# A change to a kernel

A Trainium2 kernel in raw Bass. Each change is traced through the code before it is run; then its result is given, and at the end why.

## The inputs

From the reference program:

~~~python
D_MODEL = 1024
BATCH = 1
SEQ = 256
DEPTH = 2
CHUNK = 64
HEAD_DIM = 64
SB_HEADS = 4
SB_WIDTH = SB_HEADS * HEAD_DIM
SB_BLOCK = 128
POOL_WINDOWS = (2, 4, 8, 16)
N_POOL_GROUPS = len(POOL_WINDOWS)
POOL_GROUP = 64
POOL_WIDTH = N_POOL_GROUPS * POOL_GROUP
SW_Q_HEADS = 8
SW_KV_HEADS = 2
SW_GROUP = SW_Q_HEADS // SW_KV_HEADS
SW_WINDOW = 128
SW_WINDOW_CHUNKS = SW_WINDOW // CHUNK
SW_Q_WIDTH = SW_Q_HEADS * HEAD_DIM
SW_KV_WIDTH = SW_KV_HEADS * HEAD_DIM
ROPE_THETA = 10000.0
IN_SPLITS = (SB_WIDTH, SB_WIDTH, SB_WIDTH, POOL_WIDTH, SW_Q_WIDTH, SW_KV_WIDTH, SW_KV_WIDTH)
IN_COLS = sum(IN_SPLITS)
SPLIT_POINTS = tuple(int(v) for v in np.cumsum(IN_SPLITS)[:-1])
N_BRANCH = 3
D_FF = 2816
N_EXPERTS = 8
TOP_K = 2
D_FF_EXPERT = 3584
MOE_BLOCK = 256
N_DENSE = (DEPTH + 1) // 2
N_MOE = DEPTH // 2
LN_EPS = 1e-5
DEEPNORM_ALPHA = (2 * DEPTH) ** 0.25
DEEPNORM_BETA = (8 * DEPTH) ** -0.25
kernel_name = 'hybrid_streaming_sb_pool_swa_moe_trunk'
~~~

The reference program's inputs, by name, type and shape:

~~~text
x: float32 [1, 256, 1024]
c: float32 [1, 1024]
w_mod_mix: float32 [2, 1024, 3072]
b_mod_mix: float32 [2, 3072]
w_in: float32 [2, 1024, 1792]
w_pool: float32 [2, 4, 64, 64]
pool_scale: float32 [2, 256]
sinks: float32 [2, 8]
w_gate: float32 [2, 1024, 3072]
w_branch_a: float32 [2, 256, 1024]
w_branch_b: float32 [2, 256, 1024]
w_branch_c: float32 [2, 512, 1024]
w_out: float32 [2, 1024, 1024]
ln_mix_g: float32 [2, 1024]
ln_mix_b: float32 [2, 1024]
w_mod_ffn: float32 [2, 1024, 3072]
b_mod_ffn: float32 [2, 3072]
ffn_w1: float32 [1, 1024, 2816]
ffn_w3: float32 [1, 1024, 2816]
ffn_w2: float32 [1, 2816, 1024]
w_router: float32 [1, 1024, 8]
b_router: float32 [1, 8]
exp_w1: float32 [1, 8, 1024, 3584]
exp_w3: float32 [1, 8, 1024, 3584]
exp_w2: float32 [1, 8, 3584, 1024]
ln_ffn_g: float32 [2, 1024]
ln_ffn_b: float32 [2, 1024]
~~~

## The kernel

This version passes the check below. Parts that the changes do not touch are left out, as marked.

~~~python
from contextlib import ExitStack
import numpy as np
import concourse.bass as bass
from concourse import mybir
F32 = mybir.dt.float32
F32R = mybir.dt.float32r
I32 = mybir.dt.int32
ALU = mybir.AluOpType
ACT = mybir.ActivationFunctionType
AX_X = mybir.AxisListType.X
P = 128
D = 1024
KD = D // P
SEQ = 256
TT = SEQ // P
# ... lines 16 to 22 left out
D_FF, D_FFE, EXPERTS = 2816, 3584, 8
# ... lines 24 to 27 left out
BANK = 512
# ... lines 29 to 63 left out
RING, SPLIT = 6, 3
# ... lines 65 to 80 left out
def ffn_stream(width, mods):
    panels = [min(BANK, width - n) for n in range(0, width, BANK)]
# ... lines 83 to 97 left out
        self.pieces = pieces
# ... lines 99 to 105 left out
        self.landed, self.n_split, self.n = landed, n, len(pieces)
# ... lines 107 to 109 left out
DENSE_PANELS, _dense = ffn_stream(D_FF, True)
# ... lines 111 to 114 left out
NP = len(EXPERT_PANELS)
# ... lines 116 to 119 left out
PANEL_PIECES = 6
# ... lines 121 to 124 left out
HW1, HW3 = 4, 5
# ... lines 126 to 132 left out
    def __init__(self, eng, sem, base=0):
        self.eng, self.sem, self.base, self.n = eng, sem, base, 0
# ... lines 135 to 138 left out
def trunk(nc, I, consts, out):
    with ExitStack() as ctx:
        def sb(name, shape, dt=F32, scope=ctx):
            return scope.enter_context(nc.sbuf_tensor(name, shape, dt))
        def sem(name):
            return ctx.enter_context(nc.semaphore(name))
# ... lines 145 to 148 left out
        hbuf = sb("hbuf", [P, TT, D])
# ... lines 150 to 180 left out
        soft = hbuf[:, :, :].rearrange("p t d -> p (t d)")[:, 0:1536]
        yT = hbuf[:, :, :].rearrange("p t d -> p (t d)").rearrange("p (k q) -> p k q", k=KD)
        ffn = ExitStack()
        h_hi = sb("h_hi", [P, TT, D], F32R, scope=ffn)
        h_lo = sb("h_lo", [P, TT, D], F32R, scope=ffn)
        yacc = sb("yacc", [P, TT, D], scope=ffn)
# ... lines 187 to 189 left out
        gT_hi = sb("gT_hi", [P, 2, 4, P], F32R, scope=ffn)
        gT_lo = sb("gT_lo", [P, 2, 4, P], F32R, scope=ffn)
# ... lines 192 to 195 left out
        w_rt_lo = sb("w_rt_lo", [P, KD, EXPERTS], F32R, scope=ffn)
        zeros = sb("zeros", [P, BANK], F32R, scope=ffn)
        rt = sb("rt", [P, 8, TT, EXPERTS], scope=ffn)
        rs = sb("rs", [P, 8, TT, 1], scope=ffn)
        posm = sb("posm", [P, TT, EXPERTS + 1], scope=ffn)
# ... lines 201 to 206 stand in the diff
        tri = cst[:, C_TRI:C_TRI + P]
        iota = cst[:, C_IOTA:C_IOTA + SEQ]
        sw_mask = cst[:, C_SWM:C_SWM + P]
        raw_loaded = [sem(f"raw_loaded{i}") for i in range(RING)]
        piece_used = sem("piece_used")
        split_hi = sem("split_hi")
        split_used = sem("split_used")
# ... lines 214 to 218 left out
        acc_free, acc_zero, yacc_zero = sem("acc_free"), sem("acc_zero"), sem("yacc_zero")
        zeros_set = sem("zeros_set")
        c_ready = sem("c_ready")
        out_stored = sem("out_stored")
        var_ready, std_ready = sem("var_ready"), sem("std_ready")
# ... lines 224 to 230 stand in the diff
        suffix_sent, logw_ready, expw_ready, w_ready = sem("suffix_sent"), sem("logw_ready"), sem("expw_ready"), sem("w_ready")
        ya_sent, ya_ready = sem("ya_sent"), sem("ya_ready")
        rope_ready, cT_sent, cT_ready = sem("rope_ready"), sem("cT_sent"), sem("cT_ready")
        pool_sent, pooled_ready, yb_sent, yb_ready = sem("pool_sent"), sem("pooled_ready"), sem("yb_sent"), sem("yb_ready")
        sc_sent, sc_ready, exp_ready, prob_ready = sem("sc_sent"), sem("sc_ready"), sem("exp_ready"), sem("prob_ready")
        pT_sent, pT_ready, yc_sent, yc_ready = sem("pT_sent"), sem("pT_ready"), sem("yc_sent"), sem("yc_ready")
        v_ready, gate_ready = sem("v_ready"), sem("gate_ready")
        branch_read, out_sent, y_sent = sem("branch_read"), sem("out_sent"), sem("y_sent")
        yT_hi_ready, yT_lo_ready = sem("yT_hi_ready"), sem("yT_lo_ready")
        merged_ready, mT_sent, mT_hi_ready, mT_lo_ready = sem("merged_ready"), sem("mT_sent"), sem("mT_hi_ready"), sem("mT_lo_ready")
# ... lines 241 to 258 left out
        def bank(b, n=BANK):
            return ps[:, b, 0:n]
        @block.sync
        def _(sp):
            sp.sem_inc(piece_used, RING)
            sp.sem_inc(split_used, SPLIT)
# ... lines 265 to 318 left out
            for t in range(TT):
                sp.wait_ge(x_ready, 2 * DEPTH + 1 + t)
# ... lines 321 to 323 left out
        def _(gp):
# ... lines 325 to 336 left out
            for layer in range(DEPTH):
# ... lines 338 to 346 left out
                gp.sem_inc(acc_free, 1)
# ... lines 348 to 351 left out
                if layer < 1:
                    gp.wait_ge(gate_sent, 2)
                    fresh_acc(I["b_mod_mix"][1:2, :], 2)
                    gp.wait_ge(x_ready, 2)
                    ln_rows(I["ln_ffn_g"][0], I["ln_ffn_b"][0])
                else:
                    gp.wait_ge(x_ready, 4)
# ... lines 359 to 364 left out
        def _(act):
            A = nc.scalar.activation
            def round_piece(stretch, i, load_base, split_base):
                j = stretch.split_no[i]
                act.wait_ge(raw_loaded[i % RING], load_base[i % RING] + stretch.loads[i])
                act.wait_ge(split_used, split_base + j + 1)
                nc.scalar.copy(w_hi[:, j % SPLIT, :], w_raw[:, i % RING, :]).then_inc(split_hi, 1)
            def stream(stretch, load_base, split_base, after):
                for i, piece in enumerate(stretch.pieces):
                    if piece[0] == "mod" or i < SPLIT:
                        continue
                    j = stretch.split_no[i]
                    after(j - SPLIT)
                    round_piece(stretch, i, load_base, split_base)
                for j in range(stretch.n_split - SPLIT, stretch.n_split):
                    after(j)
            def root(n, t):
                act.wait_ge(var_ready, n)
                A(std[:, t:t + 1], veps[:, t:t + 1], ACT.Sqrt).then_inc(std_ready, 1)
            def one_plus_scale(sub, free):
                act.wait_ge(mod_sent, sub + 1)
                for c in range(2):
                    ins = A(bank(free + 2 + c), bank(free + 2 + c), ACT.Identity, bias=1.0)
                ins.then_inc(scale_ready, 1)
            def one_plus_gate(sub, held):
                act.wait_ge(gate_sent, sub + 1)
                for c in range(2):
                    ins = A(gate1[:, c * BANK:(c + 1) * BANK], bank(held + 2 + c), ACT.Identity, bias=1.0)
                ins.then_inc(gate1_ready, 1)
            def round_h(sub, t, held):
                for c in range(2):
                    act.wait_ge(hT_sent, sub * 4 + 2 * t + c + 1)
# ... lines 397 to 412 stand in the diff
            for t in range(TT):
                root(t + 1, t)
            one_plus_scale(0, 4)
            round_h(0, 0, 0)
            round_piece(MIX, 0, MOD0.landed, 0)
            round_piece(MIX, 1, MOD0.landed, 0)
            round_piece(MIX, 2, MOD0.landed, 0)
            one_plus_gate(0, 0)
            round_h(0, 1, 0)
            for layer in range(DEPTH):
                sbase = layer * LAYER_SPLITS
                chain = Chain(act, act_mix, layer * ACT_MIX_STEPS)
                def used(j):
                    act.wait_ge(split_used, sbase + j + 1 + SPLIT)
# ... lines 427 to 430 left out
                def probs_T(t):
                    act.wait_ge(pT_sent, layer * 2 + t + 1)
                    A(probT[:, :, :], ps[:, 4:6, :].rearrange("p b (i q) -> p (b i) q", q=P), ACT.Copy).then_inc(pT_ready, 1)
                def yc_out(t):
                    act.wait_ge(yc_sent, layer * 2 + t + 1)
                    A(yT[:, 4:8, t * P:(t + 1) * P], bank(6).rearrange("p (i q) -> p i q", q=P), ACT.Copy).then_inc(yc_ready, 1)
                def after(j):
                    if j in (1, 3, 5):
                        used(j)
                        n = j // 2
                        for t in range(TT):
                            A(proj[:, t, n * BANK:(n + 1) * BANK], bank(2 * t + n % 2), ACT.Copy).then_inc(proj_ready, 1)
# ... lines 443 to 447 left out
                    if j == 5:
                        act.wait_ge(z_sent, layer + 1)
                        A(z[:, 0:1024], ps[:, 4:6, :].rearrange("p b q -> p (b q)"), ACT.Copy)
                        A(z[:, 1024:1536].rearrange("p (b q) -> p b q", b=2), ps[:, 6:8, 0:256], ACT.Copy).then_inc(z_ready, 1)
                        act.wait_ge(z_ready, layer + 1)
                        chain.step(A(soft, z[:, :], ACT.Abs))
                    if j == 6:
                        used(j)
                        for t in range(TT):
# ... lines 457 to 459 left out
                            A(proj[:, t, VC:PROJ], bank(2 * t + 1)[:, P:2 * P], ACT.Copy).then_inc(proj_ready, 1)
# ... lines 461 to 466 left out
                    if j == 11:
# ... lines 468 to 472 left out
                        A(yT[:, 0:2, :], bank(7).rearrange("p (k q) -> p k q", k=2), ACT.Copy).then_inc(ya_ready, 1)
                    if j == 12:
                        act.wait_ge(pool_sent, layer + 1)
                        A(proj[:, :, QA:KA], bank(7).rearrange("p (k q) -> p k q", k=2), ACT.Copy).then_inc(pooled_ready, 1)
                        A(v_even[0:HD, :], proj[0:HD, 1, VC:PROJ], ACT.Copy)
                        A(v_even[HD:P, :], proj[HD:P, 0, VC:PROJ], ACT.Copy).then_inc(v_ready, 1)
# ... lines 479 to 494 left out
                    if j >= 8 and j % 2 == 0 and j <= 18:
                        used(j)
                        g = (j - 8) // 2
                        for t in range(TT):
                            A(gates[:, t, g * BANK:(g + 1) * BANK], bank(2 * t + g % 2), ACT.Sigmoid).then_inc(gate_ready, 1)
                    if j == 17:
# ... lines 501 to 503 left out
                        A(actT_hi[:, 0:4, :], yT[:, 0:4, :], ACT.Copy).then_inc(yT_hi_ready, 1)
                    if j == 19:
                        act.wait_ge(yc_ready, layer * 2 + 2)
                        A(actT_hi[:, 4:8, :], yT[:, 4:8, :], ACT.Copy).then_inc(yT_hi_ready, 1)
                    if j == 22:
                        merged_T(0)
                    if j == 23:
                        merged_T(1)
                def merged_T(n):
                    act.wait_ge(mT_sent, layer * 2 + n + 1)
                    A(actT_hi[:, 4 * n:4 * n + 4, :].rearrange("p k (t q) -> p t k q", t=TT),
                      ps[:, 2 - 2 * n:4 - 2 * n, :].rearrange("p t (k q) -> p t k q", k=4), ACT.Copy).then_inc(mT_hi_ready, 1)
                layer_loads = [MIX.landed[s] + DENSE.landed[s] for s in range(RING)]
                stream(MIX, [layer * layer_loads[s] + MOD0.landed[s] for s in range(RING)], sbase, after)
                assert chain.n == ACT_MIX_STEPS, chain.n
                norms(layer * 2 + 1, layer * 8 + 2, 0, 4,
                      lambda i: round_piece(DENSE, i, [layer * layer_loads[s] + MOD0.landed[s] + MIX.landed[s] for s in range(RING)],
                                            sbase + MIX.n_split))
                def panel_events(stretch, panels, split_base, panel0, blocks):
                    first_b = {stretch.split_no[i]: p[1] for i, p in enumerate(stretch.pieces) if p[0] == "B" and p[2] == 0}
                    last = {(p[0], p[1]): stretch.split_no[i] for i, p in enumerate(stretch.pieces) if p[0] != "mod"}
                    last = {v: k for k, v in last.items()}
                    last_turn = stretch.split_no[stretch.pieces.index(("C", len(panels) - 2, last_turn_after(panels)))]
                    def gT_part(p):
# ... lines 528 to 534 stand in the diff
                        if kind == "A":
                            act.wait_ge(split_used, split_base + j + 1 + SPLIT)
                            if p:
                                act.wait_ge(gated_ready, panel0 + p)
                            w = panels[p]
                            for b in range(blocks):
                                ins = A(silu[:, b, 0:w], ps[:, HW1 + 2 * b, 0:w], ACT.Silu)
# ... lines 542 to 544 left out
                        if j == last_turn:
                            gT_part(len(panels) - 1)
                    return after
                if layer < 1:
                    stream(DENSE, [MOD0.landed[s] + MIX.landed[s] for s in range(RING)], MIX.n_split,
                           panel_events(DENSE, DENSE_PANELS, MIX.n_split, 0, 2))
                    norms(2, 6, 4, 0, lambda i: round_piece(MIX, i, [layer_loads[s] + MOD0.landed[s] for s in range(RING)], LAYER_SPLITS))
                else:
                    act.wait_ge(rt_loaded, 32)
                    A(w_rt_hi[:, :, :], w_rt[:, :, :], ACT.Copy).then_inc(rt_hi, 1)
                    for t in range(TT):
                        ins = A(h_hi[:, t, :], hbuf[:, t, :], ACT.Copy)
                    ins.then_inc(hh_ready, 1)
                    act.wait_ge(logitsT_sent, 1)
                    A(place[0:EXPERTS, 0, :], ps[0:EXPERTS, ROUTE, 0:SEQ], ACT.Copy).then_inc(logitsT_ready, 1)
# ... lines 560 to 565 left out
                    def gathered_rows(b, n):
                        act.wait_ge(gathered_hi[b], n)
                        A(actT_hi[:, :, b * P:(b + 1) * P],
                          ps[:, 4:6, :].rearrange("p c (k q) -> p (c k) q", q=P), ACT.Copy).then_inc(xg_hi_ready[b], 1)
                    gathered_rows(0, 1)
                    with nc.Fori(0, EXPERTS, engines=[act.engine], hint_back_edge=True, head_slot={act.engine: 0}) as e:
                        count = act.value_load(counts_i[0:1, bass.ds(e, 1)], min_val=0, max_val=SEQ)
                        def expert(blocks, packed=False, few=False):
                            whole = 1 if packed else blocks
                            def round_at(i, loads, done):
                                act.wait_ge(raw_loaded[i % RING], loads + (moe_loads[i % RING] + (i // RING + 1) * 16))
                                act.wait_ge(split_used, done + i + 1)
                                nc.scalar.copy(w_hi[:, i % SPLIT, :], w_raw[:, i % RING, :]).then_inc(split_hi, 1)
                            def gate_of(a_last, done, panel, fold_no, first=False):
                                act.wait_ge(split_used, done + (a_last + 1 + SPLIT))
                                if not first:
                                    act.wait_ge(gated_ready, panel)
                                if packed:
                                    A(fold[:, 0, :], ps[HALF_P:P, HW1 + 2, :], ACT.Copy).then_inc(fold_copied, 1)
# ... lines 585 to 590 left out
                            def fold_up(b_last, done):
                                act.wait_ge(split_used, done + (b_last + 1 + SPLIT))
                                A(fold[:, 1, :], ps[HALF_P:P, HW3 + 2, :], ACT.Copy).then_inc(fold_copied, 1)
# ... lines 594 to 599 left out
                            def places():
# ... lines 601 to 607 left out
                                else:
                                    act.sem_inc(place_copied, 1)
# ... lines 610 to 614 left out
                            else:
                                act.sem_inc(xg_hi_ready[1], 1)
                            if not packed:
                                act.sem_inc(fold_copied, FOLDS)
# ... lines 619 to 641 left out
                            ahead = (NP - 2) * PANEL_PIECES
# ... lines 643 to 646 left out
                            def tail(last):
# ... lines 648 to 651 left out
                                act.wait_ge(split_used, done0 + (EXPERT.n_split + SPLIT))
# ... lines 653 to 675 left out
        def _(dve):
            TS, TTn, STT, RED = nc.vector.tensor_scalar, nc.vector.tensor_tensor, nc.vector.scalar_tensor_tensor, nc.vector.tensor_reduce
            def rest_of_piece(stretch, i, split_base):
                j = stretch.split_no[i]
                dve.wait_ge(split_hi, split_base + j + 1)
                TTn(w_lo[:, j % SPLIT, :], w_raw[:, i % RING, :], w_hi[:, j % SPLIT, :].bitcast(F32),
                    ALU.subtract).then_inc(piece_used, 1)
            def mod_piece(stretch, i, load_base, piece_base, step_base, acc_no):
# ... lines 684 to 690 left out
                dve.wait_ge(raw_loaded[i % RING], load_base[i % RING] + stretch.loads[i])
# ... lines 692 to 717 left out
            def statistics(chain, src, t):
                for c in range(2):
                    ins = nc.vector.bn_stats(stats[:, t, c, :], src[:, t, c * BANK:(c + 1) * BANK])
                chain.step(ins)
                nc.vector.memset(veps[:, t:t + 1], 0.0)
                chain.step(nc.vector.bn_aggr(mv[:, t, :], stats[:, t, :, :].rearrange("p c s -> p (c s)")))
                TS(veps[:, t:t + 1], mv[:, t, 1:2], EPS, None, ALU.add).then_inc(var_ready, 1)
# ... lines 725 to 727 left out
            def halves(t):
                return [hbuf[:, t, c * BANK:(c + 1) * BANK] for c in range(2)]
            def residual(chain, f, t):
                for c, part in enumerate(halves(t)):
                    ins = TTn(part, f(t, c), gate1[:, c * BANK:(c + 1) * BANK], ALU.mult)
                chain.step(ins)
                for c, part in enumerate(halves(t)):
                    ins = STT(part, x[:, t, c * BANK:(c + 1) * BANK], ALPHA, part, ALU.mult, ALU.add)
                chain.step(ins)
            def layer_norm(chain, t):
                chain.step(STT(hbuf[:, t, :], hbuf[:, t, :], mv[:, t, 0:1], lnrow[:, 0, :], ALU.subtract, ALU.mult))
                return STT(x[:, t, :], hbuf[:, t, :], rstd[:, t:t + 1], lnrow[:, 1, :], ALU.mult, ALU.add)
            def modulate(chain, t, free):
                for c, part in enumerate(halves(t)):
                    ins = STT(part, x[:, t, c * BANK:(c + 1) * BANK], mv[:, t, 0:1], bank(free + 2 + c), ALU.subtract, ALU.mult)
                chain.step(ins)
                for c, part in enumerate(halves(t)):
                    STT(part, part, rstd[:, t:t + 1], bank(free + c), ALU.mult, ALU.add).then_inc(h_ready, 1)
            def rest_of_h(sub, t, held):
                for c in range(2):
                    dve.wait_ge(hT_hi_ready, sub * 4 + 2 * t + c + 1)
                    at = (slice(None), slice(4 * c, 4 * c + 4), slice(t * P, (t + 1) * P))
# ... lines 750 to 756 stand in the diff
                statistics(chain, hbuf, 0)
                dve.wait_ge(ln_loaded, n_ln)
# ... lines 759 to 778 stand in the diff
            dve.sem_inc(x_ready, 1)
            chain = Chain(dve, dve_start)
            for t in range(TT):
                statistics(chain, x, t)
            dve.sem_inc(added, 4)
            for t in range(TT):
                inverse_std(chain, t + 1, t)
            for i in range(MOD0.n):
# ... lines 787 to 791 left out
                if i == MOD_SHIFT_SCALE + 2:
                    rest_of_h(0, 0, 0)
            for i in range(SPLIT):
                rest_of_piece(MIX, i, 0)
            rest_of_h(0, 1, 0)
            for layer in range(DEPTH):
# ... lines 798 to 822 left out
                def shift_scores(t):
# ... lines 824 to 832 left out
                    TTn(scores[:, :, :], raw, mx.unsqueeze(2).broadcast_to([P, 8, P]), ALU.subtract).then_inc(sc_ready, 1)
# ... lines 834 to 839 left out
                def gated_branch(n, br, first_bank):
# ... lines 841 to 843 left out
                    ins.then_inc(branch_read, 1)
                    dve.wait_ge(branch_read, layer * 6 + BRANCH_ORDER.index((br, n)) + 1)
                def gate_columns(n, br, t):
                    return gates[:, t, br * D + n * BANK:br * D + (n + 1) * BANK]
                def after(j):
# ... lines 849 to 877 left out
                    if j == 19:
                        dve.wait_ge(gate_ready, layer * 12 + 12)
                        yT_rest(1)
                        dve.wait_ge(split_used, sbase + 20 + SPLIT)
# ... lines 882 to 886 left out
                    if j == 20:
                        dve.wait_ge(split_used, sbase + 21 + SPLIT)
# ... lines 889 to 893 left out
                    if j in (22, 23):
                        n = j - 22
                        dve.wait_ge(mT_hi_ready, layer * 2 + n + 1)
                        part = (slice(None), slice(4 * n, 4 * n + 4), slice(None))
                        TTn(actT_lo[part].rearrange("p k (t q) -> p t k q", t=TT),
                            ps[:, 2 - 2 * n:4 - 2 * n, :].rearrange("p t (k q) -> p t k q", k=4),
                            actT_hi[part].bitcast(F32).rearrange("p k (t q) -> p t k q", t=TT), ALU.subtract).then_inc(mT_lo_ready, 1)
                    if j in (21, 22):
                        n = j - 21
                        dve.wait_ge(split_used, sbase + j + 1 + SPLIT)
                        gated_branch(n, 2, 2 - 2 * n)
                        for t in range(TT):
                            TTn(hbuf[:, t, n * BANK:(n + 1) * BANK], gate_columns(n, 0, t), gate_columns(n, 2, t), ALU.add).then_inc(merged_ready, 1)
                def yT_rest(c):
                    dve.wait_ge(yT_hi_ready, layer * 2 + c + 1)
                    part = (slice(None), slice(4 * c, 4 * c + 4), slice(None))
                    TTn(actT_lo[part], yT[part], actT_hi[part].bitcast(F32), ALU.subtract).then_inc(yT_lo_ready, 1)
# ... lines 911 to 913 left out
                norms(chain, layer * 2 + 1, layer * 8 + 2, 0, 4, lambda t, c: bank(4 + 2 * t + c),
                      lambda t: dve.wait_ge(split_used, sbase + (MIX.n_split + SPLIT)) if t else dve.wait_ge(out_sent, layer + 1),
                      layer * 64 + 32,
                      lambda i: rest_of_piece(DENSE, i, sbase + MIX.n_split))
                assert chain.n == DVE_MIX_STEPS, chain.n
                def panel_events(stretch, panels, split_base, panel0, blocks):
                    first_b = {stretch.split_no[i]: p[1] for i, p in enumerate(stretch.pieces) if p[0] == "B" and p[2] == 0}
                    last = {(p[0], p[1]): stretch.split_no[i] for i, p in enumerate(stretch.pieces) if p[0] != "mod"}
                    last = {v: k for k, v in last.items()}
                    last_turn = stretch.split_no[stretch.pieces.index(("C", len(panels) - 2, last_turn_after(panels)))]
                    def gT_part(p):
# ... lines 925 to 932 stand in the diff
                        if j in first_b and first_b[j]:
                            gT_part(first_b[j] - 1)
                        w = panels[p]
                        if kind == "B":
                            dve.wait_ge(split_used, split_base + j + 1 + SPLIT)
                            dve.wait_ge(silu_ready, panel0 + p + 1)
                            for b in range(blocks):
                                ins = TTn(gated[:, b, 0:w], silu[:, b, 0:w], ps[:, HW3 + 2 * b, 0:w], ALU.mult)
                            ins.then_inc(gated_ready, 1)
                        if j == last_turn:
                            gT_part(len(panels) - 1)
                    return after
                if layer < 1:
                    chain = Chain(dve, dve_ffn, 0)
                    stream(DENSE, [MOD0.landed[s] + MIX.landed[s] for s in range(RING)], MIX.n_split,
                           MOD0.n + MIX.n, 6 * MODS, 2, panel_events(DENSE, DENSE_PANELS, MIX.n_split, 0, 2))
                    norms(chain, 2, 6, 4, 0, lambda t, c: bank(2 * t + c),
                          lambda t: dve.wait_ge(split_used, LAYER_SPLITS + SPLIT) if t else dve.wait_ge(y_sent, 1), 64,
                          lambda i: rest_of_piece(MIX, i, LAYER_SPLITS))
                    assert chain.n == DVE_DENSE_STEPS, chain.n
                else:
# ... lines 954 to 956 left out
                    TTn(w_rt_lo[:, :, :], w_rt[:, :, :], w_rt_hi[:, :, :].bitcast(F32), ALU.subtract).then_inc(rt_lo, 1)
# ... lines 958 to 977 left out
                    TTn(gap, m2, m1, ALU.subtract).then_inc(gap_ready, 1)
# ... lines 979 to 1007 left out
                    with nc.Fori(0, EXPERTS, engines=[dve.engine], hint_back_edge=True, head_slot={dve.engine: 0}) as e:
                        count = dve.value_load(counts_i[0:1, bass.ds(e, 1)], min_val=0, max_val=SEQ)
                        def expert(blocks, packed=False, few=False):
                            whole = 1 if packed else blocks
                            def rest_at(i, done):
                                dve.wait_ge(split_hi, done + (i + 1))
                                TTn(w_lo[:, i % SPLIT, :], w_raw[:, i % RING, :], w_hi[:, i % SPLIT, :].bitcast(F32),
                                    ALU.subtract).then_inc(piece_used, 1)
                            def fold_add(m, fold_no):
                                dve.wait_ge(fold_copied, fold_no + (m + 1))
                                TTn(fold[:, m, :], fold[:, m, :], ps[0:HALF_P, (HW1, HW3)[m] + 2, :], ALU.add).then_inc(fold_added, 1)
                            def gate_of(b_last, done, panel, fold_no):
                                if packed:
                                    fold_add(1, fold_no)
                                dve.wait_ge(split_used, done + (b_last + 1 + SPLIT))
# ... lines 1023 to 1043 left out
                            else:
                                dve.sem_inc(xg_lo_ready[1], 1)
                            if not packed:
                                dve.sem_inc(fold_added, FOLDS)
                                dve.sem_inc(packed_ready, 1)
# ... lines 1049 to 1078 left out
                            def tail(last):
# ... lines 1080 to 1083 left out
                                dve.wait_ge(split_used, done0 + (EXPERT.n_split + SPLIT))
# ... lines 1085 to 1090 left out
                                for t in range(TT):
                                    for c in range(2):
                                        dve.wait_ge(scattered, e * 4 + 2 * t + c + 1)
                                        part = yacc[:, t, c * BANK:(c + 1) * BANK]
                                        TTn(part, part, bank(2 * t + c), ALU.add).then_inc(added, 1)
# ... lines 1096 to 1115 left out
                    for t in range(TT):
                        inverse_std(chain, 15 + t, t)
                        layer_norm(chain, t).then_inc(x_ready, 1)
                    assert chain.n == DVE_ROUTE_STEPS, chain.n
        @block.tensor
        def _(pe):
            MM, TR = nc.tensor.matmul, nc.tensor.transpose
            def product(to, hi, lo, w_h, w_l, first, last):
                MM(to, hi, w_h, start=first, stop=False)
                MM(to, hi, w_l, start=False, stop=False)
                return MM(to, lo, w_h, start=False, stop=last)
            def packed_product(to, packed, _, w_h, w_l, first, last):
                MM(to, packed, w_h, start=first, stop=False)
                return MM(to, packed, w_l, start=False, stop=last)
            def split_piece(j, k, n, width):
                at = slice(k * width + n, k * width + n + min(width, BANK))
                return w_hi[:, j % SPLIT, at], w_lo[:, j % SPLIT, at]
            def h_transposed(sub, t, first_bank):
                for c in range(2):
                    pe.wait_ge(h_ready, sub * 4 + 2 * t + c + 1)
                    for k in range(4):
                        ins = TR(ps[:, first_bank + c, k * P:(k + 1) * P], hbuf[:, t, (4 * c + k) * P:(4 * c + k + 1) * P], ident)
                    ins.then_inc(hT_sent, 1)
            def send_modulation(free):
                for q in range(4):
                    ins = MM(bank(free + q), ones, mod_acc[:, q * BANK:(q + 1) * BANK], start=True, stop=True)
                ins.then_inc(mod_sent, 1)
            def open_sublayer(sub, free, held, gate_pieces=None):
                send_modulation(free)
# ... lines 1145 to 1150 stand in the diff
            def second_tile(sub, held):
                pe.wait_ge(gate1_ready, sub + 1)
                h_transposed(sub, 1, held + 2)
            def open_tile(sub, t, c):
                pe.wait_ge(hT_hi_ready, sub * 4 + 2 * t + c + 1)
                pe.wait_ge(hT_lo_ready, sub * 4 + 2 * t + c + 1)
# ... lines 1157 to 1161 left out
            for layer in range(DEPTH):
                pbase = layer * LAYER_PIECES + MOD0.n
                def project(j, n, h, width=BANK, tiles=range(TT)):
                    ks = range(4 * h, 4 * h + 4) if width == BANK else range(KD)
                    for t in tiles:
                        for k in ks:
                            w = split_piece(j, k - ks[0], 0, width)
                            ins = product(bank(2 * t + n % 2, width), *chunk(k, t), *w, k == 0, k == KD - 1)
                    if TT - 1 in tiles:
                        ins.then_inc(split_used, 1)
# ... lines 1172 to 1179 left out
                def suffix_sums():
# ... lines 1181 to 1185 left out
                    MM(bank(6), tri, soft[:, 1024:1536], start=True, stop=True).then_inc(suffix_sent, 1)
# ... lines 1187 to 1243 left out
                def project_out(j, n, h, t):
                    for k in range(4 * h, 4 * h + 4):
                        ins = product(bank(4 + 2 * t + n), *chunk(k, t), *split_piece(j, k % 4, 0, BANK), k == 0, k == KD - 1)
                    return ins
                def merged_T(n):
                    pe.wait_ge(merged_ready, layer * 4 + 2 * n + 2)
                    for t in range(TT):
                        for k in range(4):
                            ins = TR(ps[:, 2 - 2 * n + t, k * P:(k + 1) * P], hbuf[:, t, (4 * n + k) * P:(4 * n + k + 1) * P], ident)
                    ins.then_inc(mT_sent, 1)
# ... lines 1254 to 1285 left out
                        turn_probs(1)
                    if j == 18:
                        band_values(1)
                for i in range(SPLIT):
                    if i < 2:
# ... lines 1291 to 1298 stand in the diff
                    project(i, *MIX.pieces[i][1:], tiles=[1])
                for i, piece in enumerate(MIX.pieces):
                    if piece[0] == "mod" or i < SPLIT:
                        continue
                    j = MIX.split_no[i]
# ... lines 1304 to 1309 left out
                    elif kind == "gate":
# ... lines 1311 to 1319 left out
                    elif kind == "branch":
# ... lines 1321 to 1331 left out
                        for br, ks, first_bank, read in groups:
                            if read:
                                pe.wait_ge(branch_read, layer * 6 + read)
                            for t in range(TT):
                                for k in ks:
                                    ins = product(bank(first_bank + t), *chunk(k, t), *split_piece(j, k % 4, 0, BANK), k == ks[0], k == ks[-1])
# ... lines 1338 to 1366 stand in the diff
                    def turn(p):
                        pe.wait_ge(gated_ready, panel0 + p + 1)
                        for b in range(blocks):
                            for c in range(panels[p] // P):
                                ins = TR(ps[:, HW1 + 2 * b, c * P:(c + 1) * P], gated[:, b, c * P:(c + 1) * P], ident)
                        ins.then_inc(gT_sent, 1)
                    def up(j, kind, h, width, b):
                        ks = range(4 * h, 4 * h + 4) if width == BANK else range(KD)
                        for k in ks:
                            ins = product(bank({"A": HW1, "B": HW3}[kind] + 2 * b, width), *chunk(k, b), *split_piece(j, k - ks[0], 0, width),
# ... lines 1377 to 1386 stand in the diff
                        for i in range(SPLIT):
                            if i < 2:
                                open_tile(1, b, i)
                            kind, p, h = stretch.pieces[i]
                            pe.wait_ge(piece_used, piece_base + i + 1 + RING)
# ... lines 1392 to 1399 stand in the diff
                        j, h = stretch.split_no[i], rest[0]
                        width = panels[p]
                        pe.wait_ge(piece_used, piece_base + i + 1 + RING)
                        if kind in "AB":
                            if kind == "A" and p == 1 and h == 0:
# ... lines 1405 to 1407 left out
                            for b in range(blocks):
                                ins = up(j, kind, h, width, b)
                                if b == blocks - 1:
                                    ins.then_inc(split_used, 1)
                                if kind == "B" and h == 0 and p and b == 0:
                                    pe.wait_ge(silu_ready, panel0 + p + 1)
                                    turn(p - 1)
                        else:
# ... lines 1416 to 1430 stand in the diff
                            ins.then_inc(split_used, 1)
                            if p == len(panels) - 2 and h == last_turn_after(panels):
                                turn(p + 1)
                if layer < 1:
                    swiglu(DENSE, DENSE_PANELS, MOD0.n + MIX.n, 0, 2)
# ... lines 1436 to 1441 stand in the diff
                    pe.wait_ge(rt_lo, 1)
                    for k in range(KD):
                        ins = product(ps[0:EXPERTS, ROUTE, 0:SEQ], w_rt_hi[:, k, :], w_rt_lo[:, k, :], actT_hi[:, k, :], actT_lo[:, k, :],
                                      k == 0, k == KD - 1)
# ... lines 1446 to 1472 left out
                    with nc.Fori(0, EXPERTS, engines=[pe.engine], hint_back_edge=True) as e:
                        count = pe.value_load(counts_i[0:1, bass.ds(e, 1)], min_val=0, max_val=SEQ)
                        def expert(blocks, packed=False, few=False):
# ... lines 1476 to 1481 left out
                            else:
                                pe.sem_inc(gathered_hi[1], 1)
                                pe.sem_inc(gathered_lo[1], 1)
# ... lines 1485 to 1494 left out
                            def turn(gates):
                                pe.wait_ge(gated_ready, gates)
                                for b in range(blocks):
                                    n = HALF_P if b and packed else P
                                    for c in range(BANK // P):
                                        ins = TR(ps[:, HW1 + 2 * b, c * P:c * P + n], gated[0:n, b, c * P:(c + 1) * P], ident[0:n, 0:n])
                                ins.then_inc(gT_sent, 1)
                            def up(i, kind, h, done, between=None):
                                pe.wait_ge(piece_used, done + (i + 1 + RING))
                                for b in range(blocks):
# ... lines 1505 to 1507 left out
                                    if b == blocks - 1:
                                        ins.then_inc(split_used, 1)
# ... lines 1510 to 1515 left out
                            def down(i, h, done, closes=False):
                                pe.wait_ge(piece_used, done + (i + 1 + RING))
                                for b in range(blocks):
                                    for c in range(2):
                                        k = 2 * h + c
                                        for n in range(2):
                                            ins = (packed_product if few else multiply(b))(bank(2 * b + n), gT_hi[:, b, k, :], gT_lo[:, b, k, :], *split_piece(i, c, n * BANK, D),
                                                              False, closes and k == 3)
                                ins.then_inc(split_used, 1)
# ... lines 1525 to 1599 left out
~~~

## The check

Each version is built for the chip and then run in the instruction-level simulator with its race detector on. The run must end, and the outputs must be finite and agree with the reference within bounds. A version can fail by a data race, a semaphore race, a deadlock, NaN or inf, wrong values, a read of memory that it has not written, or a refusal by the build. The simulator fills memory that was never written with NaN and refuses most reads of bytes that still belong to an earlier tile. The race detector takes semaphore waits and drains, with what follows from them, as order. Queue order serves between TensorE's matmuls and transposes, except in the row-tile case below; on another engine it does not order a compute instruction's write after an earlier compute instruction's read, whatever the distance. It also counts as data races, when nothing orders them, two engines on one PSUM bank and 32-partition quadrant, reads included; two matmuls from different row tiles of one tiling mode into one bank and quadrant; and two Pool instructions in which different Q7 cores both read or both write the same 16 partitions, the cores being counted from each operand's start partition. A wait on an engine's compute instruction covers its earlier compute instructions. Most reads of SBUF or PSUM bytes last written under another tensor's name are refused, padding included.

## Change 1, to the kernel above

~~~diff
--- before.py
+++ after.py
@@ -201,6 +201,10 @@
         wsel = sb("wsel", [P, TT, EXPERTS + 1], scope=ffn)
         ffn.close()
         ps = ctx.enter_context(nc.psum_tensor("ps", [P, 8, BANK], F32))
+        gT_end_hi, gT_end_lo = (h_lo[:, part, 0:BANK].rearrange("p (b c q) -> p b c q", b=2, q=P) for part in range(2))
+        assert 2 * DENSE_PANELS[-1] == BANK
+        def gT_parts(p, panels):
+            return (gT_end_hi, gT_end_lo) if p == len(panels) - 1 else (gT_hi, gT_lo)
         ident = cst[:, C_IDENT:C_IDENT + P]
         ones = cst[:, C_ONES:C_ONES + P]
         past = cst[:, C_PAST:C_PAST + P]
@@ -224,7 +228,7 @@
         mod_sent = sem("mod_sent")
         gate_sent, scale_ready, gate1_ready = sem("gate_sent"), sem("scale_ready"), sem("gate1_ready")
         h_ready, hT_sent, hT_hi_ready, hT_lo_ready = sem("h_ready"), sem("hT_sent"), sem("hT_hi_ready"), sem("hT_lo_ready")
-        x_ready = sem("x_ready")
+        x_ready, rows_read = sem("x_ready"), sem("rows_read")
         dve_start, dve_mix, dve_ffn, act_mix = sem("dve_start"), sem("dve_mix"), sem("dve_ffn"), sem("act_mix")
         proj_ready, aT_sent, aT_ready = sem("proj_ready"), sem("aT_sent"), sem("aT_ready")
         z_sent, z_ready, softplus_ready, soft_ready = sem("z_sent"), sem("z_ready"), sem("softplus_ready"), sem("soft_ready")
@@ -397,16 +401,16 @@
                     A(actT_hi[:, 4 * c:4 * c + 4, t * P:(t + 1) * P],
                       bank(held + 2 * t + c).rearrange("p (k q) -> p k q", k=4), ACT.Copy).then_inc(hT_hi_ready, 1)
             def norms(sub, n, free, held, ahead):
+                root(n + 1, 0)
                 ahead(0)
-                root(n + 1, 0)
-                ahead(1)
                 root(n + 2, 0)
                 one_plus_scale(sub, free)
+                round_h(sub, 0, held)
+                ahead(1)
                 root(n + 3, 1)
                 ahead(2)
-                round_h(sub, 0, held)
+                one_plus_gate(sub, held)
                 root(n + 4, 1)
-                one_plus_gate(sub, held)
                 round_h(sub, 1, held)
             act.wait_ge(c_loaded, 16)
             A(c_act[:, :], c_act[:, :], ACT.Silu).then_inc(c_ready, 1)
@@ -528,7 +532,7 @@
                         act.wait_ge(gT_sent, panel0 + p + 1)
                         w = panels[p]
                         for b in range(blocks):
-                            ins = A(gT_hi[:, b, 0:w // P, :], ps[:, HW1 + 2 * b, 0:w].rearrange("p (c q) -> p c q", q=P), ACT.Copy)
+                            ins = A(gT_parts(p, panels)[0][:, b, 0:w // P, :], ps[:, HW1 + 2 * b, 0:w].rearrange("p (c q) -> p c q", q=P), ACT.Copy)
                         ins.then_inc(gT_hi_ready, 1)
                     def after(j):
                         kind, p = last.get(j, ("", 0))
@@ -750,7 +754,6 @@
                     TTn(actT_lo[at], bank(held + 2 * t + c).rearrange("p (k q) -> p k q", k=4), actT_hi[at].bitcast(F32),
                         ALU.subtract).then_inc(hT_lo_ready, 1)
             def norms(chain, sub, n, free, held, f, f_done, n_ln, ahead):
-                ahead(0)
                 dve.wait_ge(gate1_ready, sub)
                 f_done(0)
                 residual(chain, f, 0)
@@ -759,20 +762,22 @@
                 inverse_std(chain, n + 1, 0)
                 chain.step(layer_norm(chain, 0))
                 statistics(chain, x, 0)
-                ahead(1)
-                f_done(1)
-                residual(chain, f, 1)
-                statistics(chain, hbuf, 1)
+                ahead(0)
                 inverse_std(chain, n + 2, 0)
                 dve.wait_ge(scale_ready, sub + 1)
                 modulate(chain, 0, free)
+                f_done(1)
+                residual(chain, f, 1)
+                dve.sem_inc(rows_read, 1)
+                rest_of_h(sub, 0, held)
+                ahead(1)
+                statistics(chain, hbuf, 1)
+                ahead(2)
                 inverse_std(chain, n + 3, 1)
                 chain.step(layer_norm(chain, 1))
-                rest_of_h(sub, 0, held)
                 statistics(chain, x, 1)
                 inverse_std(chain, n + 4, 1)
                 modulate(chain, 1, free)
-                ahead(2)
                 rest_of_h(sub, 1, held)
                 dve.sem_inc(x_ready, 1)
             dve.wait_ge(x_loaded, 16)
@@ -925,8 +930,8 @@
                         dve.wait_ge(gT_hi_ready, panel0 + p + 1)
                         w = panels[p]
                         for b in range(blocks):
-                            ins = TTn(gT_lo[:, b, 0:w // P, :], ps[:, HW1 + 2 * b, 0:w].rearrange("p (c q) -> p c q", q=P),
-                                      gT_hi[:, b, 0:w // P, :].bitcast(F32), ALU.subtract)
+                            hi, lo = (part[:, b, 0:w // P, :] for part in gT_parts(p, panels))
+                            ins = TTn(lo, ps[:, HW1 + 2 * b, 0:w].rearrange("p (c q) -> p c q", q=P), hi.bitcast(F32), ALU.subtract)
                         ins.then_inc(gT_lo_ready, 1)
                     def after(j):
                         kind, p = last.get(j, ("", 0))
@@ -1145,6 +1150,9 @@
                 h_transposed(sub, 0, held)
                 if gate_pieces is not None:
                     pe.wait_ge(piece_used, gate_pieces + RING)
+                    send_gate(sub, held)
+            def send_gate(sub, held):
+                pe.wait_ge(rows_read, sub)
                 for q in range(2):
                     ins = MM(bank(held + 2 + q), ones, mod_acc[:, (4 + q) * BANK:(5 + q) * BANK], start=True, stop=True)
                 ins.then_inc(gate_sent, 1)
@@ -1291,8 +1299,9 @@
                         open_tile(layer * 2, 0, i)
                     pe.wait_ge(piece_used, pbase + i + 1 + RING)
                     project(i, *MIX.pieces[i][1:], tiles=[0])
-                    if i == 1:
-                        second_tile(layer * 2, 0)
+                    if layer and i == 0:
+                        send_gate(2, 0)
+                second_tile(layer * 2, 0)
                 for i in range(SPLIT):
                     if i < 2:
                         open_tile(layer * 2, 1, i)
@@ -1338,29 +1347,25 @@
                                     if j == 22 and t == 1 and k == 5:
                                         merged_T(0)
                         ins.then_inc(split_used, 1)
-                    elif h == 0:
-                        if n == 0:
-                            pe.wait_ge(mT_hi_ready, layer * 2 + 1)
-                            pe.wait_ge(mT_lo_ready, layer * 2 + 1)
-                        if n == 0:
-                            pe.wait_ge(branch_read, layer * 6 + 4)
+                    elif (n, h) == (0, 0):
+                        pe.wait_ge(mT_hi_ready, layer * 2 + 1)
+                        pe.wait_ge(mT_lo_ready, layer * 2 + 1)
+                        pe.wait_ge(branch_read, layer * 6 + 4)
                         for t in range(TT):
                             ins = project_out(j, n, h, t)
                         ins.then_inc(split_used, 1)
+                        merged_T(1)
+                    elif (n, h) == (1, 0):
+                        project_out(j, n, h, 0)
+                    else:
                         if n == 0:
-                            merged_T(1)
-                    elif n == 0:
-                        continue
-                    else:
-                        pe.wait_ge(mT_hi_ready, layer * 2 + 2)
-                        pe.wait_ge(mT_lo_ready, layer * 2 + 2)
-                        for t in range(TT):
-                            for m in range(2):
-                                ins = project_out(j - 1 + m, m, h, t)
-                                if t == TT - 1:
-                                    ins.then_inc(split_used, 1)
-                            if t == 0:
-                                ins.then_inc(out_sent, 1)
+                            pe.wait_ge(mT_hi_ready, layer * 2 + 2)
+                            pe.wait_ge(mT_lo_ready, layer * 2 + 2)
+                        ins = project_out(j, n, h, 0)
+                        if n == 1:
+                            ins.then_inc(out_sent, 1)
+                            for m, (n, h) in enumerate([(1, 0), (0, 1), (1, 1)]):
+                                project_out(j - 2 + m, n, h, 1).then_inc(split_used, 1)
                     after(j)
                 open_sublayer(layer * 2 + 1, 0, 4)
                 def swiglu(stretch, panels, piece_base, panel0, blocks):
@@ -1377,10 +1382,11 @@
                                           k == 0, k == KD - 1)
                         return ins
                     def down(j, p, h, b):
+                        hi, lo = gT_parts(p, panels)
                         for c in range(2):
                             k = 2 * h + c
                             for n in range(2):
-                                ins = product(bank(2 * b + n), gT_hi[:, b, k, :], gT_lo[:, b, k, :], *split_piece(j, c, n * BANK, D),
+                                ins = product(bank(2 * b + n), hi[:, b, k, :], lo[:, b, k, :], *split_piece(j, c, n * BANK, D),
                                               p == 0 and k == 0, p == len(panels) - 1 and k == panels[p] // P - 1)
                         return ins
                     for b in range(blocks):
@@ -1392,8 +1398,10 @@
                             ins = up(i, kind, h, panels[p], b)
                             if b == blocks - 1:
                                 ins.then_inc(split_used, 1)
-                            if b == 0 and i == 1:
-                                second_tile(1, 4)
+                            if b == 0 and i == 0:
+                                send_gate(1, 4)
+                        if b == 0:
+                            second_tile(1, 4)
                     for i, (kind, p, *rest) in enumerate(stretch.pieces):
                         if kind == "mod" or i < SPLIT:
                             continue
@@ -1416,15 +1424,14 @@
                             if h == 0:
                                 pe.wait_ge(gT_hi_ready, panel0 + p + 1)
                                 pe.wait_ge(gT_lo_ready, panel0 + p + 1)
-                            if j == stretch.n_split - 2:
-                                continue
-                            if j == stretch.n_split - 1:
-                                for b in range(blocks):
-                                    ins = down(j - 1, p - 1, 1, b)
-                                    if b == blocks - 1:
-                                        ins.then_inc(split_used, 1)
-                                    ins = down(j, p, h, b)
-                                    ins.then_inc(split_used if b == blocks - 1 else y_sent, 1)
+                            if j >= stretch.n_split - SPLIT:
+                                ins = down(j, p, h, 0)
+                                if j == stretch.n_split - SPLIT:
+                                    turn(p + 1)
+                                if j == stretch.n_split - 1:
+                                    ins.then_inc(y_sent, 1)
+                                    for m, (_, p, h) in enumerate(stretch.pieces[-SPLIT:]):
+                                        down(j - SPLIT + 1 + m, p, h, 1).then_inc(split_used, 1)
                                 continue
                             for b in range(blocks):
                                 ins = down(j, p, h, b)
@@ -1436,6 +1443,7 @@
                     pe.wait_ge(piece_used, LAYER_PIECES + MOD0.n + RING)
                     open_sublayer(2, 4, 0)
                 else:
+                    send_gate(3, 4)
                     second_tile(3, 4)
                     open_tile(3, 0, 1)
                     open_tile(3, 1, 1)
~~~

### Trace

1. Hunks in order.
- `gT_end_hi`, `gT_end_lo`: views of `h_lo[:, 0, 0:512]` and `h_lo[:, 1, 0:512]`, shape [128,2,2,128], with `gT_parts` choosing them for the last panel.
- New semaphore `rows_read`.
- ACT `norms` reordered. ACT `gT_part` writes through `gT_parts`.
- DVE `norms` reordered: `modulate(chain, 0, free)` now precedes `residual(chain, f, 1)`, and `rows_read` is raised. DVE `gT_part` uses the views.
- PE: `send_gate` split from `open_sublayer`. MIX start, dense start and MoE start call it later, and `second_tile` moves behind three pieces.
- PE: the last three out pieces and the last three dense C pieces run tile 0 first, then tile 1, which alone increments `split_used`.

2. Views. D_FF 2816 gives five panels of 512 and one of 256, so 2·256 = 512 holds. The slice splits as b=2, c=2, q=128. The dtype is F32R, as for `gT_hi`, so the ACT copy, the DVE subtract and the matmul operands stay legal. The writer and reader name is `h_lo` throughout. `gT_part(5)` writes c 0:2 for both b, and `down` at p=5, h=0 reads k=0,1. Every read byte is written.

3. Do those bytes belong to a live mixer tensor? `h_lo` has scope `ffn`, and the mixer allocations are left out. A mixer tensor that lives from layer 0 into layer 1 under these bytes would be damaged, but the printed lines show none. Layer 1 ACT writes such as `proj` follow `used(j)`, hence PE's last `down`.

4. Dense end. The two tail pieces treated by the old code fit C(4,1), C(5,0); the three are C(4,0), C(4,1), C(5,0), at j = n-3, n-2, n-1. At n-3: wait gT ready 5, `down(...,0)` into banks 0,1, then `turn(5)` into banks 4,6. Those banks held turn(4), whose ACT and DVE reads are closed by the wait for 5. `gT_part(5)` fires at `last_turn`, now possibly while block 1 of C(4,0) still needs `gT_hi[:,1,0:2]`; the separate view removes that overwrite. At n-1: wait ready 6, `down` b=0, `y_sent`, then m=0,1,2 give pieces j-2, j-1, j on banks 2,3, each raising `split_used`. Start and stop flags depend on p,k alone, so stop falls on p=5, k=1.

5. Is `pieces[-SPLIT:]` free of "mod" entries? The body of `ffn_stream` is left out. The old explicit `pe.wait_ge(piece_used, LAYER_PIECES + MOD0.n + RING)` would be redundant if the last piece is a C, which leaves some doubt. The printed lines do not decide it.

6. Does holding three releases starve ACT? Rounding piece n-1 waits `split_used` ≥ base+n against a start of 3, so pieces 0..n-4 suffice. The next stretch's piece 0 needs n-3 released, and PE reaches that after `y_sent` without waiting on DVE. No cycle there.

7. Out projection. The old j-1+m pairing fits the order (0,0),(1,0),(0,1),(1,1). Now (0,0) runs both tiles and `merged_T(1)`; (1,0) tile 0 goes to bank 5; (0,1) waits mT 2 and goes to bank 4; (1,1) goes to bank 5 with `out_sent`. Then j-2, j-1, j as (1,0),(0,1),(1,1) run on banks 7,6,7. DVE's residual 0, after `f_done(0)`, reads banks 4,5 while PE writes 6,7: different banks. The accumulation group in bank 6 began with (0,0) t=1, and nothing else touches that bank meanwhile. `merged_T(1)` writes 0,1.

8. Gate write against `residual` 1. Sub 1: `send_gate(1,4)` writes banks 6,7, which DVE reads in `residual(chain, f, 1)`. `rows_read` reaches 1, 2, 3 in subs 1, 2, 3, and `pe.wait_ge(rows_read, sub)` asks exactly that; sub 0 asks 0. Does `dve.sem_inc` fire early, being a sequencer operation? It follows `chain.step(ins)`. The body of `Chain.step` is left out, but dependent operations follow other steps directly, so it carries the wait. `gate1` is overwritten by ACT only after `gate_sent`, after the same point.

9. Circular wait, sub 1. DVE: residual 0, statistics (var n+1), norm, statistics (n+2), `ahead(0)`. ACT: root n+1, round piece 0, root n+2, scale. DVE: modulate 0 (h_ready 5,6). PE: transposes to banks 4,5. ACT: `round_h` 0, piece 1, root n+3. DVE: waits for PE's tile 1, residual 1, `rows_read`, rest of h, rest of piece 1, statistics (n+3). ACT passes root, rounds piece 2, then waits `gate_sent` 2. PE: piece 0 on bank 4, `send_gate`, pieces 1 and 2. PE's needs up to piece 1 were supplied earlier; piece 2 waits for DVE's `ahead(2)`. DVE `ahead(2)` sees `split_hi`, then reaches var n+4, which ACT takes after the gate. Then `second_tile` and modulate 1 finish.

10. Sub 2: banks shift to held 0, free 4. `if layer and i == 0` sends the gate into 2,3, after rows_read 2; pieces 0..2 write banks 0,1 only, and each follows the reading of its transposed half. Sub 3: `send_gate(3, 4)` precedes `second_tile(3, 4)`. Sub 0 depends on its call passing `gate_pieces`; that call is left out, though the parameter serves no other printed call.

11. DVE writes after earlier reads. `rstd[:,0]` for n+2 is written after the stepped `layer_norm`. `statistics(hbuf,1)` touches only t=1 columns. `modulate` 0 leaves no step, but residual 1's steps cover it. `memset(veps[:,1])` before n+4 follows `std_ready` n+3. Step counts are the same, so the chain asserts stand. `w_lo` slots are guarded by ACT's `split_used` wait through `split_hi`.

12. Other readers of moved state. `mod_acc` column blocks 4,5 are read later. The printed Pool line before the next `fresh_acc` waits on `gate_sent`; layer 1's wait is in unseen lines. While DVE reads banks 6,7, ACT reads 4,5. `modulate` 1 reads the free banks, which PE leaves alone until tile 1 is transposed. `actT` tile 0 is rewritten only after `hT_sent`, behind PE's tile 1 projections, and TensorE matmuls complete in program order.

13. Weighing. No fault follows from the printed lines. The riskiest new access is the gate matmul into the banks that residual 1 reads, closed by `pe.wait_ge(rows_read, sub)`. Left open are a trailing mod piece and what lies under `h_lo`. The forecast is a pass.

Verdict before the run: it passes the check (chance of passing: 74 in 100).

### Result

The version passed the check.

## Why change 1 passed

A near version failed with a data race:

~~~text
PsumBankConflict: PSUM bank conflict (core 0): PE WRITE(ps) and the earlier DVE READ(ps) both use PSUM bank 6, partitions 0-31, and nothing orders them: the earlier instruction is DVE instruction #228 and engine PE is only synchronized with DVE instructions through #227.
Prior Instruction I-2531 : DVE TensorTensor wait:S[split_used]>=30 out=[dt.float32@hbuf_set+1024:[[2048, 128], [1, 512]]] in=[dt.float32@ps_set+3072:[[4096, 128], [1, 512]], dt.float32@gate1_set:[[1024, 128], [1, 512]]] op=AluOpType.mult 
[cut]
~~~

From that version to this one:

~~~diff
--- before.py
+++ after.py
@@ -229,5 +229,5 @@
         gate_sent, scale_ready, gate1_ready = sem("gate_sent"), sem("scale_ready"), sem("gate1_ready")
         h_ready, hT_sent, hT_hi_ready, hT_lo_ready = sem("h_ready"), sem("hT_sent"), sem("hT_hi_ready"), sem("hT_lo_ready")
-        x_ready = sem("x_ready")
+        x_ready, rows_read = sem("x_ready"), sem("rows_read")
         dve_start, dve_mix, dve_ffn, act_mix = sem("dve_start"), sem("dve_mix"), sem("dve_ffn"), sem("act_mix")
         proj_ready, aT_sent, aT_ready = sem("proj_ready"), sem("aT_sent"), sem("aT_ready")
@@ -769,4 +769,5 @@
                 f_done(1)
                 residual(chain, f, 1)
+                dve.sem_inc(rows_read, 1)
                 rest_of_h(sub, 0, held)
                 ahead(1)
@@ -1150,4 +1151,7 @@
                 if gate_pieces is not None:
                     pe.wait_ge(piece_used, gate_pieces + RING)
+                    send_gate(sub, held)
+            def send_gate(sub, held):
+                pe.wait_ge(rows_read, sub)
                 for q in range(2):
                     ins = MM(bank(held + 2 + q), ones, mod_acc[:, (4 + q) * BANK:(5 + q) * BANK], start=True, stop=True)
@@ -1296,6 +1300,7 @@
                     pe.wait_ge(piece_used, pbase + i + 1 + RING)
                     project(i, *MIX.pieces[i][1:], tiles=[0])
-                    if i == 1:
-                        second_tile(layer * 2, 0)
+                    if layer and i == 0:
+                        send_gate(2, 0)
+                second_tile(layer * 2, 0)
                 for i in range(SPLIT):
                     if i < 2:
@@ -1394,6 +1399,8 @@
                             if b == blocks - 1:
                                 ins.then_inc(split_used, 1)
-                            if b == 0 and i == 1:
-                                second_tile(1, 4)
+                            if b == 0 and i == 0:
+                                send_gate(1, 4)
+                        if b == 0:
+                            second_tile(1, 4)
                     for i, (kind, p, *rest) in enumerate(stretch.pieces):
                         if kind == "mod" or i < SPLIT:
@@ -1437,4 +1444,5 @@
                     open_sublayer(2, 4, 0)
                 else:
+                    send_gate(3, 4)
                     second_tile(3, 4)
                     open_tile(3, 0, 1)
~~~

The riskiest spot is the gate matmul of sub 1. It writes `bank(held + 2 + q)`, banks 6 and 7, while DVE's `residual(chain, f, 1)` reads the tile 1 output from those same banks.

Before the change, DVE ran `residual(chain, f, 1)` ahead of `modulate(chain, 0, free)`. PE's `h_ready` waits in `h_transposed` therefore already covered the residual. The change puts `modulate` first, so `h_ready` no longer says anything about the residual.

The near version kept the gate matmuls right after `h_transposed`. Its message shows the result. DVE #228, waiting on `split_used` >= 30, reads `ps_set+3072` (bank 6) into `hbuf_set+1024` (tile 1). PE is synchronized only through #227, likely the last `h_ready` instruction. The PE instruction is cut from the message; it is likely the gate matmul with q = 0.

This version adds `dve.sem_inc(rows_read, 1)` after the residual and `pe.wait_ge(rows_read, sub)` before the matmuls. The `chain.step(ins)` calls in `residual` come before the increment, so it should not fire early; the body of `step` is not printed. The check states the rule: two engines on one PSUM bank and quadrant need an order, reads included. The Trainium skill's PSUM page says such an overlap raises `PSUM_COLLISION` on trn2. Neither version was run on a chip.

The trace in hindsight. Step 8 decided it: it matched `rows_read` 1, 2, 3 to subs 1, 2, 3 and placed the increment behind the residual's steps. It did not say why `h_ready` had stopped covering the read.

Step 11 is false in "`modulate` 0 leaves no step": `modulate` calls `chain.step(ins)` after its first two instructions; only the last two, which raise `h_ready`, are unstepped. Its closure still stands.

Steps 3, 5, 8, 10 and 12 rested partly on left-out lines: the mixer allocations, `ffn_stream`, `Chain.step`, the sub 0 opening and a Pool wait. The pass settles for the simulator that the `h_lo` views, the last three dense pieces and the sub 0 gate caused no failure.

To carry over. When a consumer's read of a PSUM bank is moved behind the increment that another engine waits on before overwriting that bank, check that a later increment, placed after the read has completed, guards the overwrite.
